# A change to a kernel

A Trainium2 kernel in Tile. Each change is traced through the code before it is run; then its result is given, and at the end why.

## The inputs

From the reference program:

~~~python
D_MODEL = 1024
BATCH = 1
SEQ = 1024
DEPTH = 2
CHUNK = 64
Q_BLOCK = 128
N_MIXERS = 2
N_A = (DEPTH + 1) // 2
N_B = DEPTH // 2
MLA_HEADS = 8
MLA_NOPE = 128
MLA_ROPE = 64
MLA_V = 128
MLA_Q_RANK = 384
MLA_KV_RANK = 256
MLA_IN = MLA_Q_RANK + MLA_KV_RANK + MLA_ROPE
ROPE_THETA = 10000.0
DIFF_HEADS = 8
DIFF_HEAD_DIM = 64
DIFF_V = 2 * DIFF_HEAD_DIM
DIFF_IN = 3 * DIFF_HEADS * 2 * DIFF_HEAD_DIM
D_FF = -(-8 * D_MODEL // (3 * 256)) * 256
ALPHA = (2 * DEPTH) ** 0.25
BETA = (8 * DEPTH) ** -0.25
LN_EPS = 1e-5
RMS_EPS = 1e-6
NEG_BIG = -1e30
kernel_name = "hybrid_mla_diffattn_deepnorm_encoder"
_drawn_inputs = setup_inputs
def setup_inputs(seed: int = 0) -> dict:
    key = jax.random.key(seed)
    ks = jax.random.split(key, 24)
    n = jax.random.normal
    f = jnp.float32
    d = D_MODEL
    return {
        "x": n(ks[0], (BATCH, SEQ, d), f),
        "mla_w_in": n(ks[1], (N_A, d, MLA_IN), f) * d ** -0.5,
        "mla_g_q": 1.0 + 0.02 * n(ks[2], (N_A, MLA_Q_RANK), f),
        "mla_g_kv": 1.0 + 0.02 * n(ks[3], (N_A, MLA_KV_RANK), f),
        "mla_w_uq": n(ks[4], (N_A, MLA_Q_RANK, MLA_HEADS * (MLA_NOPE + MLA_ROPE)), f) * MLA_Q_RANK ** -0.5,
        "mla_w_ukv": n(ks[5], (N_A, MLA_KV_RANK, MLA_HEADS * (MLA_NOPE + MLA_V)), f) * MLA_KV_RANK ** -0.5,
        "mla_w_o": n(ks[6], (N_A, MLA_HEADS * MLA_V, d), f) * (MLA_HEADS * MLA_V) ** -0.5 * BETA,
        "diff_w_in": n(ks[7], (N_B, d, DIFF_IN), f) * d ** -0.5,
        "diff_lam_q1": 0.1 * n(ks[8], (N_B, DIFF_HEAD_DIM), f),
        "diff_lam_k1": 0.1 * n(ks[9], (N_B, DIFF_HEAD_DIM), f),
        "diff_lam_q2": 0.1 * n(ks[10], (N_B, DIFF_HEAD_DIM), f),
        "diff_lam_k2": 0.1 * n(ks[11], (N_B, DIFF_HEAD_DIM), f),
        "diff_g_sub": 1.0 + 0.02 * n(ks[12], (N_B, DIFF_V), f),
        "diff_w_o": n(ks[13], (N_B, DIFF_HEADS * DIFF_V, d), f) * (DIFF_HEADS * DIFF_V) ** -0.5 * BETA,
        "ln_mix_g": 1.0 + 0.02 * n(ks[14], (DEPTH, d), f),
        "ln_mix_b": 0.02 * n(ks[15], (DEPTH, d), f),
        "ffn_w_gu": n(ks[16], (DEPTH, d, 2 * D_FF), f) * d ** -0.5,
        "ffn_w_down": n(ks[17], (DEPTH, D_FF, d), f) * D_FF ** -0.5 * BETA,
        "ln_ffn_g": 1.0 + 0.02 * n(ks[18], (DEPTH, d), f),
        "ln_ffn_b": 0.02 * n(ks[19], (DEPTH, d), f),
    }
def setup_inputs(seed=0):
    import zlib
    import numpy as np
    out = dict(_drawn_inputs(seed))
    spreads = {}
    factors = {'mla_g_q': 8.0, 'mla_g_kv': 8.0, 'diff_lam_k1': 8.0, 'diff_lam_q2': 8.0, 'diff_g_sub': 8.0}
    for name, (base, spread) in spreads.items():
        noise = np.random.default_rng([zlib.crc32(name.encode()), seed]).standard_normal(out[name].shape)
        drawn = base * np.exp(spread * noise) if base else spread * noise
        out[name] = __import__('jax').numpy.asarray(drawn.astype(out[name].dtype))
    for name, factor in factors.items():
        out[name] = (out[name] * factor).astype(out[name].dtype)
    return out
~~~

## The kernel

This version passes the check below. Parts that the changes do not touch are left out, as marked.

~~~python
import itertools
import math
from contextlib import ExitStack
import concourse.bass as bass
import concourse.tile as tile
from concourse import mybir
from concourse._compat import with_exitstack
F32 = mybir.dt.float32
F32R = mybir.dt.float32r
AF = mybir.ActivationFunctionType
ALU = mybir.AluOpType
PSUM = bass.MemoryType.PSUM
DRAM = bass.MemoryType.DRAM
P = 128
S = 1024
D = 1024
NTB = S // P
KD = D // P
H = 8
# ... lines 20 to 26 left out
ALPHA = 4.0 ** 0.25
LN_EPS = 1e-5
RMS_EPS = 1e-6
MLA_SCALE = float(192.0 ** -0.5)
LAMBDA_INIT = 0.8 - 0.6 * math.exp(-0.3)
BIGF = 3.0e38
PS_BUFS = (4, 2, 2)
# ... lines 34 to 39 stand in the diff
    tc: tile.TileContext,
    x,
    xt_in,
    w_in_a,
    w_a1,
    w_a2,
# ... lines 46 to 53 stand in the diff
    lam_k2,
    g_sub,
    w_o_b,
    ln_mix_g,
    ln_mix_b,
    w_gu,
# ... lines 60 to 69 left out
):
    nc = tc.nc
    V, A, G, T = nc.vector, nc.scalar, nc.gpsimd, nc.tensor
# ... lines 73 to 79 left out
    wp = ctx.enter_context(tc.tile_pool(name="wp", bufs=3))
    big = ctx.enter_context(tc.tile_pool(name="big", bufs=5))
    ps, ps_bufs, ps_stack = None, None, None
    def banks(name, bufs):
# ... lines 84 to 87 left out
        ps = ps_stack.enter_context(tc.tile_pool(name=name, bufs=1, space=PSUM, reuse_waits="tile"))
    banks("ps0", PS_BUFS_A)
    dr = ctx.enter_context(tc.tile_pool(name="dr", bufs=1, space=DRAM))
# ... lines 91 to 94 left out
    def f32(t):
        return t.bitcast(F32)
    def big_tile(name, dt=F32R):
        return big.tile([P, 2, 1024], dt, tag="big", name=name)
    def ps_s(name):
        return ps.tile([P, 512], F32, tag="s", bufs=ps_bufs[0], name=name)
    def ps_m(name):
        return ps.tile([P, 512], F32, tag="m", bufs=ps_bufs[1], name=name)
    def ps_t(name):
# ... lines 104 to 108 left out
    def load_w(src, cols, name, hi=None, lo=None, eng=None, raw=None, ins=False):
        if raw is None:
            raw = wp.tile([P, 1024], F32, tag="wr", bufs=2, name=f"r_{name}")
        nc.sync.dma_start(raw[:, :cols], src)
        if hi is None:
            hi = wp.tile([P, 1024], F32R, tag="wh", name=f"h_{name}")
            lo = wp.tile([P, 1024], F32R, tag="wl", name=f"l_{name}")
        A.copy(hi[:, :cols], raw[:, :cols])
        j = (eng or G).tensor_tensor(lo[:, :cols], raw[:, :cols], f32(hi[:, :cols]), ALU.subtract)
        return (hi, j.ins) if ins else (hi, lo)
    def mm3(ps_out, pairs):
        n = len(pairs)
        for i, (lh, ll, rh, rl) in enumerate(pairs):
            T.matmul(ps_out, lh, rh, start=(i == 0), stop=False)
            T.matmul(ps_out, lh, rl, start=False, stop=False)
            T.matmul(ps_out, ll, rh, start=False, stop=(i == n - 1))
    def tr(ps_out, in_):
        T.transpose(ps_out, in_, ident)
# ... lines 127 to 130 left out
    def behind(i, j):
        tc.add_manual_dep(
            i, j.name,
            mybir.DependencyInfo(mybir.DependencyClass.NoSync, mybir.DependencyReason.DATA),
            reason="kept in program order",
        )
    def layer_norm(z, sums, junk, y, g, b, name, dst, n=1):
        nmu = small(f"nmu_{name}", 2)
        V.tensor_scalar(nmu[:, 0:1], sums[:, 0:1], sums[:, 1:2], -1.0 / (32 * D), ALU.add, ALU.mult)
        V.tensor_scalar(nmu[:, 1:2], sums[:, 0:1], sums[:, 1:2], -1.0 / D, ALU.add, ALU.mult)
        ssq = small(f"ssq_{name}", 2)
        squares = [
            A.activation(
                junk[i], z[:, i * 512:(i + 1) * 512], AF.Square,
                bias=nmu[:, 0:1], scale=1.0 / 32, accum_out=ssq[:, i:i + 1],
# ... lines 146 to 148 left out
        centred = V.scalar_tensor_tensor(y, z, nmu[:, 1:2], g, ALU.add, ALU.mult)
        ve = small(f"ve_{name}")
        V.tensor_scalar(ve, ssq[:, 0:1], ssq[:, 1:2], LN_EPS, ALU.add, ALU.add)
        rs = small(f"rs_{name}")
        scaled = G.tensor_tensor(rs, ve, mhalf[:, 0:1], ALU.pow)
        for i in range(n):
            c = slice(i * D // n, (i + 1) * D // n)
# ... lines 156 to 178 stand in the diff
        nb = 1 if n <= 512 else 2
        w = n // nb
        l = lp.tile([P, 1024], F32, tag="l", name=f"l_{name}")
        mx = BIGF
        for b in range(nb):
            s = ps_s(f"s_{name}_{b}")
            ks = slice(b * w, (b + 1) * w)
            for j, (lh, rh) in enumerate(q_pass):
                T.matmul(s[:, :w], lh, rh[:, ks], start=(j == 0), stop=(j == len(q_pass) - 1))
            bv = s_bias[:, 896 - P * i + b * w:896 - P * i + (b + 1) * w]
            m = small(f"mx_{name}_{b}")
            V.tensor_tensor_reduce(l[:, ks], s[:, :w], bv, -scale, mx, ALU.add, ALU.min, m)
            mx = m
        sm = small(f"sm_{name}")
        ends["exp"] = A.activation(l[:, :n], l[:, :n], AF.Exp, bias=mx, scale=-1.0, accum_out=sm).ins
# ... lines 194 to 196 left out
    def transpose_block(ptp, pts, l, i, name):
        qc = (i % 2) * P
        for jq in range(i // 4 + 1):
            nj = min(4, i + 1 - 4 * jq)
            pt = ps_t(f"pt_{name}_{jq}")
# ... lines 202 to 204 left out
            for jp in range(2 * jq, 2 * jq + (nj + 1) // 2):
                n = min(2, i + 1 - 2 * jp)
                if i % 2 == 0:
                    pts[jp] = tuple(
                        ptp.tile([P, 2, 256], F32R, tag=f"pt{c}", name=f"pt{c}_{name}_{jp}") for c in "hl"
                    )
                src = pt[:, (jp % 2) * 256:(jp % 2) * 256 + n * P].rearrange("p (j q) -> p j q", j=n)
# ... lines 212 to 214 left out
    def pv_group(pts, g, v_of, name):
        po = ps_o(f"o_{name}")
        nj = 2 * g + 2
        for j in range(nj):
            hi, lo = pts[j // 2]
            vh, vl = v_of(j)
            c = slice(P, 256) if j == nj - 1 else slice(0, 256)
            first, last = j == 0, j == nj - 1
            for a, b, st, sp_ in ((vh, hi, first, False), (vh, lo, False, False), (vl, hi, False, last)):
                T.matmul(po[:, c], a, b[:, j % 2, c], start=st, stop=sp_, skip_group_check=True)
        return po
    def attention(score, turn, mix, fill, la, hp):
        blocks = [(h, i) for h in range(H - 1) for i in range(NTB)] + [(H - 1, i) for i in LAST_ORDER]
        for fn in fill.get(-1, ()):
# ... lines 229 to 242 left out
    def out_proj(side, w_o, o_dram, x_src, x_dst, lng, lnb, xo):
        with tc.tile_pool(name="op0", bufs=2, side=side, reuse_waits="tile") as pool:
# ... lines 245 to 258 left out
                raw = wp.tile([P, 1024], F32, tag="wr", bufs=2, name=f"r_wo0_{h}")
# ... lines 260 to 302 left out
    class OutProj:
        HEADS = H - 2
        def __init__(self, side, w_dr, o_dram, o_here, x_src, x_dst, scale):
            self.st = ExitStack()
            self.pool = self.st.enter_context(tc.tile_pool(name="op1", bufs=2, side=side, reuse_waits="tile"))
# ... lines 308 to 350 left out
        def split(self, tb, hs, o):
            oh, ol = (t[:, hs] for t in self.oh[tb])
            A.activation(oh, o, AF.Copy, scale=self.scale)
            V.scalar_tensor_tensor(ol, o, self.scale, f32(oh), ALU.mult, ALU.subtract)
        def product(self, tb, nh, heads, stop):
            if (tb, nh) not in self.m:
                where = ps_t if (nh and tb not in LAST_ORDER[:2]) or (tb, heads[0]) == (LAST_ORDER[1], self.HEADS) else ps_m
# ... lines 358 to 384 left out
        def rest(self, lng, lnb, xo):
# ... lines 386 to 402 left out
    def raw_x(y, xo, tb, name):
        c = slice((tb % 4) * P, (tb % 4) * P + P)
        pvs = []
        for kh in range(2):
            pt = ps_s(f"xTp_{name}_{kh}")
            for k in range(4):
                tr(pt[:, k * P:(k + 1) * P], y[:, (4 * kh + k) * P:(4 * kh + k + 1) * P])
            pv = pt.rearrange("p (k t) -> p k t", k=4)
            pvs.append(pv)
            if tb >= 4:
                hi, lo = (t[:, :, c] for t in xo[kh, 0])
                A.copy(hi, pv)
                V.tensor_tensor(lo, pv, f32(hi), ALU.subtract)
                A.copy(xo["r", kh, 0][:, :, c], pv)
        if tb < 4:
            b11, b12, b21, b22 = (xo["r", k, t][:, :, c] for k in range(2) for t in range(2))
            V.tensor_tensor(b12, pvs[0], b11, ALU.subtract)
            A.copy(b22, pvs[1])
            V.tensor_tensor(b11, b22, pvs[0], ALU.subtract)
            V.tensor_tensor(b21, b21, pvs[1], ALU.subtract)
            V.tensor_tensor(b21, b21, b12, ALU.add)
    def new_x(pools, name):
        xo = {}
        for kh in range(2):
            xo[kh, 0] = [
                pools[0].tile([P, 4, 512], F32R, tag=f"x{p}{kh}", name=f"x{p}{kh}_{name}", bufs=1) for p in "hl"
            ]
        for tag, pool, keys in (("ra", pools[1], ((1, 0), (1, 1))), ("rb", pools[2], ((0, 0), (0, 1)))):
            for kh, th in keys:
                xo["r", kh, th] = pool.tile([P, 4, 512], F32, tag=tag, name=f"xr{kh}{th}_{name}", bufs=2)
        return xo
    def split(dst, src, eng):
        hi, lo = dst
# ... lines 436 to 441 stand in the diff
        where = wp if tag in ("wh", "wl") else pool
        t = where.tile([P, 2, 512], F32R, tag=tag, name=f"op_{name}", bufs=6 if pool is where else 3)
        turns["last"] = split((t[:, 0], t[:, 1]), src, eng)
        return t
    def swap(side):
        return "left" if side == "right" else "right"
    def ffn(side, xo, xst, pending, layer, x_src, x_dst, lng, lnb, next_x, spare=()):
        nm = f"f{layer}"
        h_dr = [dr.tile([7, P, 4, 512], F32, name=f"h_dr{layer}_{g}") for g in range(3)]
        xst[2].close()
        st = ExitStack()
# ... lines 453 to 458 stand in the diff
        pg_dr = dr.tile([npre // 2, P, 4, 512], F32, name=f"pg_dr{layer}")
        def p1g0(n):
            t, i = (tmp[n], 2) if n in tmp and n > 1 else (pg[n // 2], 2 * (n % 2))
            return t[:, i], t[:, i + 1]
        def product(o, w, x, first):
            for k in range(4):
                kc = slice(k * P, (k + 1) * P)
                for a, b in ((0, 0), (0, 1), (1, 0)):
                    T.matmul(
                        o, w[:, a, kc], x[b][:, k, :], start=(first and k == 0 and (a, b) == (0, 0)),
                        stop=(k == 3 and a == 1), skip_group_check=True,
                    )
        def load(n):
            if n in r or n >= NFF:
                return
            r[n] = big_tile(f"gr{layer}_{n}", F32).rearrange("p a (b c) -> p (a b) c", b=2)
            nc.sync.dma_start(r[n], w_gu[layer, order[n]])
# ... lines 476 to 478 left out
            t = wp.tile([P, 2, 512], F32, tag="wr", name=f"gp{layer}_{n}", bufs=2)
# ... lines 480 to 482 left out
        begun = set()
        def prepare(n, pr):
# ... lines 485 to 498 left out
                s3 = wp.tile([P, 2, 512], F32, tag="wr", name=f"s3_{layer}_{n}", bufs=2)[:, 0]
                V.tensor_tensor(s3, a22, a11, ALU.subtract)
            src, eng = {
# ... lines 502 to 555 left out
        def activations(n, u2, u3, p1, g0):
            j, kh = n // 2, n % 2
# ... lines 558 to 578 left out
        for n in range(4):
            load_pre(n, G if n < 2 else V)
# ... lines 581 to 585 left out
        gates(2)
        r11, r12, r21, r22 = (xo["r", k, t] for k, t in ((0, 0), (0, 1), (1, 0), (1, 1)))
        xs = {}
        for key, where in (("t2", pool), ("t1", pool), ("b22", pool), ("t3", pool), ("t4", pool4)):
            xs[key] = [
                where.tile([P, 4, 512], F32R, tag=f"{key}{p}", name=f"{key}{p}_{nm}") for p in "hl"
# ... lines 592 to 597 stand in the diff
        ahead = 4
        for k in range(4):
            part("t1", k, r12, V)
        load_pre(4, V)
        for k in range(4):
            part("b22", k, r22, V)
# ... lines 604 to 606 left out
        for u in stream[:2]:
            prepare(*u)
        for k in range(4):
            V.tensor_tensor(r22[:, k], r22[:, k], r12[:, k], ALU.subtract)
            part("t2", k, r22, V)
        for u in stream[2:ahead]:
            prepare(*u)
        for k in range(4):
            part("t3", k, r11, V)
        for k in range(4):
            part("t4", k, r21, V)
        for i, u in enumerate(stream):
# ... lines 619 to 626 stand in the diff
        st = ExitStack()
        pool = st.enter_context(tc.tile_pool(name=f"fd{layer}", bufs=1, side=side, reuse_waits="tile"))
        stx = ExitStack()
        poolh = stx.enter_context(tc.tile_pool(name=f"fh{layer}", bufs=2, side=swap(side), reuse_waits="tile"))
        poolx = stx.enter_context(tc.tile_pool(name=f"fx{layer}", bufs=1, side=swap(side), reuse_waits="tile"))
        z, sums = {}, {}
        lo_half, hi_half = slice(0, 512), slice(512, 1024)
        groups = ((0, 4), (4, 8), (8, 11))
        tags = ("wh", "o", "wl", "o")
        tt = {
            j: poolx.tile([P, 2, 512], F32, tag=f"tt{j}", name=f"tt{layer}_{j}")
            for j in (range(11) if swap(side) == "left" else reversed(range(11)))
        }
        chain, in_order, banks_read = [], [], []
        def load_down(dst, src):
            i = nc.sync.dma_start(dst, src).ins
# ... lines 643 to 654 left out
        def w_block(kh, cs, name):
            for gi, (j0, j1) in enumerate(groups):
                r = big_tile(f"rw{layer}_{name}_{gi}", F32).rearrange("p a (b c) -> p (a b) c", b=2)
                src = w_dn[layer, 11 * kh + j0:11 * kh + j1, :, cs].rearrange("f p c -> p f c")
# ... lines 659 to 661 left out
        def unit(src, name, eng=G, tags=tags):
# ... lines 663 to 706 left out
        def added(half, cs, o, tb, acc=None, scale=1.0):
# ... lines 708 to 712 left out
        def finish(tb, junk, y=None):
# ... lines 714 to 721 left out
        for tb in range(4):
            z[tb] = pool.tile([P, D], F32, tag="zd", name=f"z{layer}_{tb}", bufs=4)
        hs, ws = from_h(0, "1"), b11()
        with tc.high_priority(100):
            hs, ws = (itertools.chain([next(x) for _ in range(early)], x) for x in (hs, ws))
        x4, y4 = accumulators("x", "x"), accumulators("y", "y")
        whole(x4, hs, ws, True)
        for tb in range(4, 8):
# ... lines 730 to 733 left out
        hs = from_h(3, "5")
        hs = itertools.chain([next(hs)], hs)
        for tb in (4, 5, 6, 7, 0, 1, 2, 3):
# ... lines 737 to 764 left out
        new, rest, normed = None, [], []
        if next_x is None:
            hs, ws = [], []
            for h, w in zip(from_h(2, "4", late=True), t4()):
                hs.append(h)
                ws.append(w)
                for t in range(2):
                    step(y4[t], h, w, t, False, len(hs) == 11)
            stx.close()
            last(0)
            last(1)
            for t in range(2, 4):
                for j in range(11):
                    step(y4[t], hs[j], ws[j], t, False, j == 10)
                last(t)
        else:
            gb = big_tile(f"gb_{nm}", F32)
            for i, src in enumerate((lng, lnb)):
                nc.gpsimd.dma_start(gb[:, i], src.partition_broadcast(P))
            whole(y4, from_h(2, "4", ("o",)), t4(), False)
            stx.close()
# ... lines 786 to 792 stand in the diff
                y = yb[t // 2][:, t % 2]
                V.scalar_tensor_tensor(
                    y[:, lo_half], z[t][:, lo_half], 1.0, y4[t], ALU.mult, ALU.add, accum_out=sums[t][:, 0:1]
                )
                A.copy(y[:, hi_half], z[t][:, hi_half])
            for t in range(4):
                y = yb[t // 2][:, t % 2]
                normed.append(layer_norm(
# ... lines 801 to 812 stand in the diff
    lat2 = [big_tile("ck_hi"), krp.tile([P, 2, S], F32R, tag="cklo", name="ck_lo")]
    kr1, kr2 = lat2[0][:, 1], lat2[1][:, 1]
    def lat(p, k, t0, n):
        if k < 4:
            return lat4[p][t0 // 512][:, k, t0 % 512:t0 % 512 + n]
        return lat2[p][:, 0, t0:t0 + n]
    early = ast.enter_context(tc.tile_pool(name="a1e", bufs=1))
    ba, cos, sin = (early.tile([P, S], F32, tag=n, name=n) for n in ("ba", "cos", "sin"))
    with tc.tile_pool(name="a0", bufs=2, side="right") as pool:
        xs, win = {}, []
        def load_x(tb, k0=0, k1=KD):
# ... lines 824 to 833 left out
        def load_w_in(k, n=1):
            hi = pool.tile([P, 704], F32R, tag=f"wih{k}", name=f"wih{k}", bufs=1)
            lo = pool.tile([P, 704], F32R, tag=f"wil{k}", name=f"wil{k}", bufs=1)
            raw = pool.tile([P, 704], F32, tag="wraw", name=f"wraw{k}", bufs=5)
# ... lines 838 to 856 left out
        with tc.issue_after(third):
            kt = pool.tile([P, NTB, P], F32, tag="kt", name="kt", bufs=1)
# ... lines 859 to 861 left out
        def project(tbs):
            ms = [(ps_m(f"hq{tb}"), ps_t(f"hk{tb}")) for tb in tbs]
            for k in range(KD):
                kc = slice(k * P, (k + 1) * P)
                wh, wl = win[k]
# ... lines 867 to 904 left out
        done = []
# ... lines 906 to 913 left out
        for tb, cn in done:
# ... lines 915 to 920 left out
        t = wp.tile([P, 5, 64], F32, tag="wr", name="lv", bufs=2)
        for i, src in enumerate((lam_q1, lam_k1, lam_q2, lam_k2)):
# ... lines 923 to 930 left out
    with ast as st:
        pool = st.enter_context(tc.tile_pool(name="a1", bufs=2, reuse_waits="tile"))
        vp = st.enter_context(tc.tile_pool(name="a1v", bufs=12, side="right", reuse_waits="tile"))
        lp = st.enter_context(tc.tile_pool(name="a1l", bufs=4, side="right", reuse_waits="tile"))
        ptp = st.enter_context(tc.tile_pool(name="a1p", bufs=5, side="right", reuse_waits="tile"))
        for t, src in ((cos, c_cos), (sin, c_sin), (ba, c_bias_a)):
            nc.sync.dma_start(t, src)
        vt, qr, qn, kn, wts, lt, pts = {}, {}, {}, {}, {}, {}, {}
# ... lines 939 to 961 left out
        def values(pr, tb):
# ... lines 963 to 969 left out
            vh = vp.tile([P, 256], F32R, tag="vh", name=f"vh{pr}_{tb}")
            vl = vp.tile([P, 256], F32R, tag="vl", name=f"vl{pr}_{tb}")
# ... lines 972 to 974 left out
        def q_nope(h, hf):
            if hf == 0:
                wts["h", h] = load_w(w_a1[h], 640, f"wa1_{h}")
            wh, wl = wts["h", h]
# ... lines 979 to 982 left out
            qh = pool.tile([P, 512], F32R, tag="qh", name=f"qh{h}_{hf}", bufs=3)
            ql = pool.tile([P, 512], F32R, tag="ql", name=f"ql{h}_{hf}", bufs=3)
# ... lines 985 to 987 left out
        def k_nope(h, hf):
            wh, wl = wts["h", h]
            if hf == 0:
                kn[h] = tuple(pool.tile([P, S], F32R, tag=f"kn{p}", name=f"kn{p}_{h}") for p in range(2))
            kh, kl = kn[h]
            t0 = hf * 512
            hs = slice(t0, t0 + 512)
# ... lines 995 to 999 left out
        def score_a(h, i):
            hf, c = i // 4, slice((i % 4) * P, (i % 4) * P + P)
# ... lines 1002 to 1012 left out
        def mix_a(h, g):
            hc = slice((h % 2) * P, (h % 2) * P + P)
            po = pv_group(pts.pop((h, g)), g, lambda j: tuple(v[:, hc] for v in vt[h // 2, j]), f"a{h}_{g}")
            ob = vp.tile([P, 256], F32, tag="ob", name=f"ob{h}_{g}", bufs=2)
# ... lines 1017 to 1019 left out
        def at(slot, fn, *args):
            fill.setdefault(slot, []).append(lambda: fn(*args))
        for fn, args in ((q_rope, (0, 0)), (q_nope, (0, 0)), (k_nope, (0, 0))):
            at(-1, fn, *args)
        for slot, tbs in ((0, (0, 1)), (2, (2, 3)), (3, (4, 5)), (4, (6, 7))):
# ... lines 1025 to 1029 left out
        for h in range(1, H):
            b = 8 * (h - 1)
            if h % 2 == 0:
                at(b + 2, q_rope, h // 2, 0)
                for slot, tb in ((3, 0), (4, 1), (6, 2), (7, 3), (8, 4), (8, 5), (9, 6), (11, 7)):
                    at(b + slot, values, h // 2, tb)
                at(b + 7, q_rope, h // 2, 1)
            at(b + 1, q_nope, h, 0)
            at(b + 2, k_nope, h, 0)
            at(b + (6 if h < H - 1 else 4), q_nope, h, 1)
            at(b + (7 if h < H - 1 else 5), k_nope, h, 1)
        at(12, constants)
        attention(score_a, turn_a, mix_a, fill, 2, (0, 0))
    banks("ps2", PS_BUFS)
    def x_pools(name, side):
        stacks = [ExitStack() for _ in range(3)]
        pools = [
            x.enter_context(tc.tile_pool(name=f"{n}{name}", bufs=1, side=side, reuse_waits="tile"))
# ... lines 1048 to 1058 stand in the diff
        cs = slice(c * 512, c * 512 + 512)
# ... lines 1060 to 1134 stand in the diff
            (q2, ql), k = q_slot[h, i // 4], kt[h % 2]
            (l0, r0), (l1, r1) = [
                softmax_block(
                    lp,
                    [(t[:, m * 512:m * 512 + 512][:, c], k[:, m]) for t in (q2, ql)],
                    bb, i, float(2.0 ** -(h + 1)), f"b{h}_{i}_{m}",
                )
                for m in range(2)
            ]
            G.tensor_scalar(l1[:, :n], l1[:, :n], r1, nlam, ALU.mult, ALU.mult)
            V.scalar_tensor_tensor(l0[:, :n], l0[:, :n], r0, l1[:, :n], ALU.mult, ALU.add)
            lt[h, i] = l0
# ... lines 1147 to 1154 stand in the diff
        def last_rows(tb):
            return ob[:, :, tb * P:(tb + 1) * P]
        def norm_b(h, g0=0, g1=4):
            t = lp.tile([P, S], F32, tag="l", name=f"sq{h}_{g0}")
            sqs[h, g0] = [(t[:, (g - g0) * 256:min(g + 2, g1) * 256 - g0 * 256],
                           o_rows(h, g, min(2, g1 - g))) for g in range(g0, g1, 2)]
            for sq, o in sqs[h, g0]:
                A.activation(sq, o, AF.Square)
        def norm_b2(h, g0=0, g1=4):
            parts = []
            for i, (sq, o) in enumerate(sqs.pop((h, g0))):
                m = ps_s(f"ms{h}_{g0}_{i}")[:, :sq.shape[1]]
                T.matmul(m, ones, sq, start=True, stop=True)
                parts.append((sq, o, m))
            for r, _, m in parts:
                A.activation(r, m, AF.Ln, bias=eps_rms, scale=1.0)
            for r, o, _ in parts:
                A.activation(r, r, AF.Exp, scale=-0.5)
                G.tensor_tensor(o, o, r, ALU.mult)
            if h < H - 2:
                for g in range(g0, g1):
                    nc.sync.dma_start(o_dr[1][g][h], o_rows(h, g))
        fill = {}
        def at(slot, fn, *args):
            fill.setdefault(slot, []).append(lambda: fn(*args))
# ... lines 1180 to 1209 stand in the diff
        at(8 * H - 6, norm_b, H - 1, 3, 4)
        at(8 * H - 5, norm_b2, H - 1, 3, 4)
        at(8 * H - 4, norm_b, H - 1, 2, 3)
        at(8 * H - 3, norm_b2, H - 1, 2, 3)
# ... lines 1214 to 1219 stand in the diff
        at(b, begin_out)
        for slot, what, args in (
            (3, "early", (first, (0, 1))), (4, "early", (first, (2, 3))), (5, "early", (first, (4, 5))),
            (8, "early", (second, tuple(range(H - 2)))), (9, "late", (first,)),
        ):
            at(b + slot, lambda what, *a: getattr(proj[0], what)(*a), what, *args)
# ... lines 1226 to 1228 left out
    xo, stacks = x_pools("m1", "left")
    pending = proj[0].rest(ln_mix_g[1], ln_mix_b[1], xo)
    banks("ps4", PS_BUFS)
    ffn("right", xo, stacks, pending, 1, xs_dr[2], out, ln_ffn_g[1], ln_ffn_b[1], None)
    ps_stack.close()
def kernel(**inputs):
    import numpy as np
    import concourse.bacc as bacc
    from concourse.bass_utils import run_bass_kernel_spmd
    a = {k: np.asarray(v) for k, v in inputs.items()}
    f = np.float32
    def cc(v):
        return np.ascontiguousarray(v)
    w_uq = a["mla_w_uq"][0].reshape(NQ, P, H, 192)
    w_ukv = a["mla_w_ukv"][0].reshape(NKV, P, H, 256)
    w_a1 = np.concatenate(
        [
            w_uq[..., :128].transpose(2, 1, 0, 3).reshape(H, P, NQ * P),
            w_ukv[..., :128].transpose(2, 1, 0, 3).reshape(H, P, NKV * P),
        ],
        axis=2,
    )
# ... lines 1251 to 1261 stand in the diff
    ang = np.arange(S, dtype=f)[:, None] * inv[None, :]
    cos, sin = np.cos(ang).astype(f), np.sin(ang).astype(f)
    c_cos = np.concatenate([cos.T] * 4, axis=0)
    c_sin = np.concatenate([sin.T, -sin.T] * 2, axis=0)
    c_krope = np.concatenate([cos, cos, -sin, sin], axis=1).reshape(NTB, P, P).transpose(1, 0, 2)
    p = np.arange(P)[:, None]
    c = np.arange(S)[None, :]
    masked = (p < 64) & (c >= 960)
    c_bias_a = np.where(masked, f(-1e30), f(0.0)).astype(f)
    c_bias_b = np.where(masked, f(-1e30), -np.abs(896 + p - c).astype(f)).astype(f)
    arrays = {
        "x": a["x"].reshape(S, D),
        "xt": cc(a["x"].reshape(NTB, P, KD, P).transpose(0, 3, 2, 1)).reshape(NTB, P, D),
        "w_in_a": a["mla_w_in"].reshape(KD, P, 704),
        "w_a1": w_a1,
        "w_a2": w_a2,
# ... lines 1278 to 1285 stand in the diff
        "lam_k2": a["diff_lam_k2"].reshape(64),
        "g_sub": a["diff_g_sub"].reshape(P, 1),
        "w_o_b": a["diff_w_o"].reshape(H, P, D),
        "ln_mix_g": a["ln_mix_g"],
        "ln_mix_b": a["ln_mix_b"],
        "w_gu": w_gu,
        "w_dn": a["ffn_w_down"].reshape(2, NFF, P, D),
        "ln_ffn_g": a["ln_ffn_g"],
        "ln_ffn_b": a["ln_ffn_b"],
        "c_ident": np.eye(P, dtype=f),
# ... lines 1296 to 1303 left out
    for name, v in arrays.items():
        v = cc(v)
        dram[f"in_{name}"] = v
        args.append(nc.dram_tensor(f"in_{name}", v.shape, mybir.dt.from_np(v.dtype), kind="ExternalInput").ap())
    args.append(nc.dram_tensor("out_0_dram", (S, D), F32, kind="ExternalOutput").ap())
# ... lines 1309 to 1312 left out
~~~

## The check

Each version is built for the chip and then run in the instruction-level simulator with its race detector on. The run must end, and the outputs must be finite and agree with the reference within bounds. A version can fail by a data race, a semaphore race, a deadlock, NaN or inf, wrong values, a read of memory that it has not written, or a refusal by the build. The simulator fills memory that was never written with NaN and refuses most reads of bytes that still belong to an earlier tile. Tile gives a tile its slot at its first write; tiles of one tag take their slots in the order in which the code first writes them, while other ready work may be reordered; a deadlock over slots is found when the kernel is built.

## Change 1, to the kernel above

~~~diff
--- before.py
+++ after.py
@@ -34,6 +34,10 @@
 PS_BUFS_A = (2, 3, 3)
 PS_BUFS_B = (3, 2, 2, 1)
 LAST_ORDER = (6, 7, 4, 5, 2, 3, 0, 1)
+UNITS = tuple(u for pr in range(H // 2) for u in (("qk", 2 * pr), ("v", pr), ("qk", 2 * pr + 1)))
+NU = len(UNITS)
+PER = 3
+V_SLOTS = ((0, 5, 1, 2), (3, 5, 4, 0), (1, 3, 2, 5), (4, 3, 0, 1))
 @with_exitstack
 def trunk(
     ctx: ExitStack,
@@ -46,8 +50,8 @@
     g_q,
     g_kv,
     w_o_a,
-    w_b_qk,
-    w_b_v,
+    w_b,
+    w_b_raw,
     lam_q1,
     lam_k1,
     lam_q2,
@@ -156,23 +160,6 @@
             V.scalar_tensor_tensor(y[:, c], y[:, c], rs, b[:, c], ALU.mult, ALU.add)
             nc.sync.dma_start(dst[:, c], y[:, c])
         return squares[0].ins, centred.ins, scaled.ins
-    def to_xT(y, xT, tb, name, where):
-        hf, c = tb // 4, (tb % 4) * P
-        for kq in range(0, KD, 4):
-            pt = where[kq // 4](f"xTp_{name}_{kq}")
-            for k in range(4):
-                tr(pt[:, k * P:(k + 1) * P], y[:, (kq + k) * P:(kq + k + 1) * P])
-            pv = pt.rearrange("p (k t) -> p k t", k=4)
-            hi = xT[0][hf][:, kq:kq + 4, c:c + P]
-            lo = xT[1][hf][:, kq:kq + 4, c:c + P]
-            A.copy(hi, pv)
-            V.tensor_tensor(lo, pv, f32(hi), ALU.subtract)
-    def new_xT(pool, name):
-        t = {
-            (p, hf): pool.tile([P, KD, 512], F32R, tag=f"xT{p}{hf}", name=f"xT{p}{hf}_{name}")
-            for hf in range(2) for p in range(2)
-        }
-        return [[t[p, hf] for hf in range(2)] for p in range(2)]
     ends = {}
     def softmax_block(lp, q_pass, s_bias, i, scale, name):
         n = (i + 1) * P
@@ -436,6 +423,7 @@
         A.copy(hi, src)
         return eng.tensor_tensor(lo, src, f32(hi), ALU.subtract).ins
     turns = {"op": 0}
+    aside = []
     def op_unit(src, eng, name, tags=("wh", "wl"), pool=None):
         tag = tags[turns["op"] % len(tags)]
         turns["op"] += 1
@@ -453,6 +441,7 @@
         pool = st.enter_context(tc.tile_pool(name=f"ff{layer}", bufs=1, side=side, reuse_waits="tile"))
         pool4 = st.enter_context(tc.tile_pool(name=f"ft{layer}", bufs=1, side=swap(side), reuse_waits="tile"))
         pool_a = xst[3]
+        aside.append(pool4)
         order = [j + 11 * i for j in range(NFF // 2) for i in range(2)]
         npre = 6
         r, tmp, ops, acc, hp, pg = {}, {}, {}, {}, {}, {}
@@ -592,6 +581,7 @@
             ]
         def part(key, k, src, eng):
             split([t[:, k] for t in xs[key]], src[:, k], eng)
+        all_spare, spare = spare, list(spare)
         stream = [(n, pr) for n in range(2) for pr in "53"]
         for n in range(NFF):
             stream += [(n, pr) for pr in ("674" if n < 2 else "67543" if n < npre else "1627543")]
@@ -619,8 +609,8 @@
             if i + ahead < len(stream):
                 prepare(*stream[i + ahead])
             consume(*u)
-            if i % 5 == 0 and 40 <= i < 40 + 5 * len(spare):
-                spare[i // 5 - 8]()
+            while spare and (len(all_spare) - len(spare) + 1) * 120 <= (i - 16) * len(all_spare):
+                spare.pop(0)()
         st.close()
         for i in (1, 0):
             xst[i].close()
@@ -786,7 +776,7 @@
             new = next_x()
             with tc.high_priority(60):
                 for t in range(4, 8):
-                    to_xT(z[t], new, t, f"{nm}_{t}", (ps_s, ps_s))
+                    raw_x(z[t], new, t, f"{nm}_{t}")
             yb = [big_tile(f"y_{nm}_{i}", F32) for i in range(2)]
             junk = wp.tile([P, 2, 512], F32, tag="wr", name=f"junk_{nm}", bufs=2)
             for t in range(4):
@@ -801,12 +791,16 @@
                     y, sums[t], [junk[:, 0], junk[:, 1]], y, gb[:, 0], gb[:, 1], f"{nm}_{t}",
                     x_dst[t * P:(t + 1) * P, :],
                 ))
-                rest.append(lambda t=t, y=y: to_xT(y, new, t, f"{nm}_{t}", (ps_t, ps_s)))
+                rest.append(lambda t=t, y=y: raw_x(y, new, t, f"{nm}_{t}"))
         st.close()
         return new, rest, normed
     o_dr = [[dr.tile([H, P, 256], F32, name=f"o_dr{l}_{g}") for g in range(4)] for l in range(2)]
     wo_dr = [dr.tile([P, 2, D], F32, name=f"wo_dr{h}") for h in range(H)]
     xs_dr = [dr.tile([S, D], F32, name=f"xs_dr{l}") for l in range(3)]
+    ws_dr = [dr.tile([4, P, 4, P], F32, name=f"ws_dr{u}") for u in range(NU)]
+    x_dr = {p: dr.tile([P, 4, 2, 512], F32, name=f"x_dr{p}") for p in "1267453"}
+    p1_dr = [dr.tile([P, 512], F32, name=f"p1_dr{u}") for u in range(PER, 2 * PER)]
+    qk_dr = [[dr.tile([P, S], F32, name=f"qk_dr{h}_{i}") for i in range(2)] for h in range(H)]
     lat4 = [[big_tile(f"c{p}{hf}").rearrange("p a (b t) -> p (a b) t", b=2) for hf in range(2)] for p in range(2)]
     ast = ExitStack()
     krp = ast.enter_context(tc.tile_pool(name="krp", bufs=1))
@@ -1048,11 +1042,16 @@
             for x, n in zip(stacks, ("xo", "xa", "xb"))
         ]
         return new_x(pools, name), stacks + [pools[1]]
-    xst, wts = ExitStack(), {}
+    xst, rst, xop = ExitStack(), ExitStack(), []
     def next_x():
         pool = xst.enter_context(tc.tile_pool(name="xp0", bufs=1, side="right", reuse_waits="tile"))
-        wts["v", 0] = [load_w(w_b_v[0, kh], 1024, f"wbv0_{kh}") for kh in range(2)]
-        return new_xT(pool, "f0")
+        xop.extend(pool.tile([P, 4, 2, 512], F32R, tag=f"xop{i}", name=f"xop{i}") for i in range(2))
+        pool = rst.enter_context(tc.tile_pool(name="xr0", bufs=1, side="right", reuse_waits="tile"))
+        new = {(kh, 0): [xop[kh][:, :, p] for p in range(2)] for kh in range(2)}
+        for kh in range(2):
+            for th in range(2):
+                new["r", kh, th] = pool.tile([P, 4, 512], F32, tag=f"r{kh}{th}", name=f"xb{kh}{th}")
+        return new
     xo, stacks = x_pools("m0", "right")
     pending = out_proj("left", w_o_a, o_dr[0], x, xs_dr[0], ln_mix_g[0], ln_mix_b[0], xo)
     def split_wo(h, c):
@@ -1060,75 +1059,128 @@
         raw = wp.tile([P, 1024], F32, tag="wr", name=f"pwo{h}_{c}", bufs=2)[:, :512]
         nc.sync.dma_start(raw, w_o_b[h][:, cs])
         nc.sync.dma_start(wo_dr[h][:, :, cs], f32(op_unit(raw, V, f"pwo{h}_{c}")))
-    xT, rest, normed = ffn(
+    def combine(u, k):
+        t = aside[-1].tile([P, 4, P], F32, tag="ws", name=f"ws{u}_{k}", bufs=2)
+        nc.sync.dma_start(t, w_b_raw[u, k])
+        G.tensor_tensor(t[:, 3], t[:, 2], t[:, 3], ALU.add)
+        G.tensor_tensor(t[:, 2], t[:, 0], t[:, 2], ALU.subtract)
+        G.tensor_tensor(t[:, 0], t[:, 3], t[:, 0], ALU.subtract)
+        G.tensor_tensor(t[:, 1], t[:, 1], t[:, 0], ALU.subtract)
+        nc.sync.dma_start(ws_dr[u][k], t)
+    xo, rest, normed = ffn(
         "left", xo, stacks, pending, 0, xs_dr[0], xs_dr[1], ln_ffn_g[0], ln_ffn_b[0], next_x,
-        [lambda h=h, c=c: split_wo(h, c) for h in range(H) for c in range(2)],
+        [fn for u in range(NU) for fn in (
+            *(lambda u=u, k=k: combine(u, k) for k in range(4)),
+            *(lambda i=i: split_wo(i // 2, i % 2) for i in range(u * 2 * H // NU, (u + 1) * 2 * H // NU)),
+        )],
     )
     banks("ps3", PS_BUFS_B)
     with ExitStack() as st:
-        lp = st.enter_context(tc.tile_pool(name="b1l", bufs=5, reuse_waits="tile"))
         pool = st.enter_context(tc.tile_pool(name="b1", bufs=2, reuse_waits="tile"))
-        ptp = st.enter_context(tc.tile_pool(name="b1p", bufs=4, reuse_waits="tile"))
+        ws_st = ExitStack()
+        ws = ws_st.enter_context(tc.tile_pool(name="w0", bufs=1, reuse_waits="tile"))
         bb = pool.tile([P, S], F32, tag="bb", name="bb", bufs=1)
         nc.sync.dma_start(bb, c_bias_b)
         vt, lt, pts, sqs, q_slot = {}, {}, {}, {}, {}
-        qt = [big_tile(f"bq{j}") for j in range(2)]
-        kt = [big_tile(f"bk{j}") for j in range(2)]
-        ob = big_tile("bo", F32)
-        q_hi = [qt[0][:, 0], qt[0][:, 1], qt[1][:, 0]]
-        q_lo = [qt[1][:, 1]] + [pool.tile([P, S], F32R, tag=f"ql{j}", name=f"ql{j}", bufs=1) for j in range(2)]
-        for ql in q_lo:
-            for mp in range(2):
-                b = slice(64 - mp * 64, 128 - mp * 64)
-                z = bb[b, :512]
-                i = G.tensor_tensor(ql[b, mp * 512:mp * 512 + 512], z, z, ALU.subtract).ins
-                behind(i, normed[-1][2])
-        def values_b(pr, tb):
-            if ("v", pr) not in wts:
-                wts["v", pr] = [load_w(w_b_v[pr, kh], 1024, f"wbv{pr}_{kh}") for kh in range(2)]
-            w = wts["v", pr]
-            hf, c = tb // 4, slice((tb % 4) * P, (tb % 4) * P + P)
-            m = ps_m(f"bv{pr}_{tb}")
-            mm3(m[:, :256], [
-                (xT[0][hf][:, k, c], xT[1][hf][:, k, c],
-                 w[k // 4][0][:, (k % 4) * 256:(k % 4) * 256 + 256],
-                 w[k // 4][1][:, (k % 4) * 256:(k % 4) * 256 + 256])
-                for k in range(KD)
-            ])
-            vh = pool.tile([P, 256], F32R, tag="vh", name=f"bvh{pr}_{tb}", bufs=10)
-            vl = pool.tile([P, 256], F32R, tag="vl", name=f"bvl{pr}_{tb}", bufs=10)
-            i = A.copy(vh, m[:, :256])
-            j = V.tensor_tensor(vl, m[:, :256], f32(vh), ALU.subtract)
-            vt[pr, tb] = (vh, vl)
-            return i.ins, j.ins
-        def proj_b(h, which, hf):
-            if (which, h) not in wts:
-                wts[which, h] = load_w(w_b_qk[h, which], 1024, f"wb{h}_{which}")
-            wh, wl = wts[which, h]
+        ql_t = [pool.tile([P, S], F32R, tag=f"ql{j}", name=f"ql{j}", bufs=1) for j in range(2)]
+        src_t, low, wops, slots = {}, {}, {}, {"n": 0}
+        def out_of(u, c, t, tile):
+            kind, i = UNITS[u]
+            if kind == "qk":
+                nc.sync.dma_start(qk_dr[i][c][:, (1 - t) * 512:(2 - t) * 512], tile)
+                return
+            h = 2 * i + c
+            m = ps_m(f"vT{h}_{t}")
+            for j in range(4):
+                tr(m[:, j * P:(j + 1) * P], tile[:, j * P:(j + 1) * P])
+            n = V_SLOTS[i][2 * c + t]
+            v = (pool if n < 5 else vx).tile([P, 2, 512], F32R, tag=f"v{n}", name=f"v{h}_{t}", bufs=1)
+            split((v[:, 0], v[:, 1]), m, V)
+            vt[h, 1 - t] = v
+        def w_op(u, p):
+            raw = ws.tile([P, 4, P], F32, tag="rw", name=f"rw{u}_{p}", bufs=3)
+            if p in "124":
+                src = w_b[u, :, {"1": 0, "2": 1, "4": 3}[p]].rearrange("p (k c) -> p k c", k=4)
+            else:
+                src = ws_dr[u][:, :, {"6": 0, "3": 1, "7": 2, "5": 3}[p]].rearrange("k p c -> p k c")
+            nc.sync.dma_start(raw, src)
+            wops[u, p] = op_unit(raw.rearrange("p k c -> p (k c)"), G, f"b{u}_{p}")
+        def stage(tag, u):
+            return ws.tile([P, 512], F32, tag=tag, name=f"{tag}_{u}", bufs={"s0": slots["s0"], "s2": 3, "ct": 2}[tag])
+        def multiply(u, p):
+            w, x = wops.pop((u, p)), xop[src_t[p]]
+            m = ps_m(f"bp{u}_{p}")
+            for k in range(4):
+                kc = slice(k * P, (k + 1) * P)
+                for a, b in ((0, 0), (0, 1), (1, 0)):
+                    T.matmul(m, w[:, a, kc], x[:, k, b, :], start=(k == 0 and a == b), stop=(k == 3 and a == 1))
+            if p == "1":
+                low[u, 0] = stage("s0", u)
+                A.copy(low[u, 0], m)
+                if u >= PER and u < 2 * PER:
+                    nc.sync.dma_start(p1_dr[u - PER], low[u, 0])
+                return
+            if p == "6" and PER <= u < 2 * PER:
+                low[u, 0] = stage("s0", u)
+                nc.sync.dma_start(low[u, 0], p1_dr[u - PER])
+            s0 = low[u, 0]
+            if p == "2":
+                c = stage("ct", u)
+                V.tensor_tensor(c, s0, m, ALU.add)
+                out_of(u, 0, 0, c)
+            elif p == "6":
+                V.tensor_tensor(s0, s0, m, ALU.add)
+            elif p == "7":
+                low[u, 2] = stage("s2", u)
+                V.tensor_tensor(low[u, 2], s0, m, ALU.add)
+            elif p == "4":
+                c = stage("ct", u)
+                V.tensor_tensor(c, low[u, 2], m, ALU.add)
+                out_of(u, 1, 0, c)
+            elif p == "5":
+                V.tensor_tensor(low[u, 2], low[u, 2], m, ALU.add)
+                V.tensor_tensor(s0, s0, m, ALU.add)
+                out_of(u, 1, 1, low.pop((u, 2)))
+            else:
+                V.tensor_tensor(s0, s0, m, ALU.add)
+                out_of(u, 0, 1, low.pop((u, 0)))
+        def place(p):
+            src_t[p] = slots["n"] % 2
+            slots["n"] += 1
+            return xop[src_t[p]]
+        def fetch(p):
+            x = place(p).bitcast(F32)
+            for k in range(4):
+                nc.sync.dma_start(x[:, k], x_dr[p][:, k])
+        def form(p):
+            x = place(p)
+            for k in range(4):
+                if p == "6":
+                    t = ws.tile([P, 512], F32, tag="tt", name=f"t2_{k}", bufs=1)
+                    V.tensor_tensor(t, xo["r", 1, 1][:, k], xo["r", 0, 1][:, k], ALU.subtract)
+                else:
+                    t = xo["r", *{"7": (0, 0), "4": (1, 0), "5": (0, 1), "3": (1, 1)}[p]][:, k]
+                split((x[:, k, 0], x[:, k, 1]), t, V)
+                nc.sync.dma_start(x_dr[p][:, k], f32(x[:, k]))
+        def fetch_qk(h, which, hf):
+            raw = wp.tile([P, 2, 512], F32, tag="wr", name=f"rq{h}_{which}_{hf}", bufs=2)
             hs = slice(hf * 512, hf * 512 + 512)
-            m = ps_m(f"bp{h}_{which}_{hf}")
-            mm3(m, [(wh[:, k * P:k * P + P], wl[:, k * P:k * P + P], xT[0][hf][:, k, :], xT[1][hf][:, k, :])
-                    for k in range(KD)])
-            sc = float(2.0 ** (h + 1) / 8.0)
+            src = qk_dr[h][which].rearrange("(m p) t -> p m t", m=2)[:, :, hs]
+            for a in (slice(0, 64), slice(64, 128)):
+                nc.sync.dma_start(raw[a], src)
             if which == 0:
+                sc = float(2.0 ** (h + 1) / 8.0)
                 j = 2 * h + (hf if h < H - 1 else 1 - hf)
                 q2, ql = q_slot[h, hf] = q_hi[j % 3], q_lo[j % 3]
-                for mp in range(2):
-                    a = slice(mp * 64, mp * 64 + 64)
-                    b = slice(64 - mp * 64, 128 - mp * 64)
-                    qh = q2[:, mp * 512:mp * 512 + 512]
-                    A.activation(qh[a], m[a, :], AF.Copy, scale=sc)
-                    V.scalar_tensor_tensor(
-                        ql[a, mp * 512:mp * 512 + 512], m[a, :], sc, f32(qh[a]), ALU.mult, ALU.subtract
-                    )
-                    nc.gpsimd.dma_start(qh[b], qh[a])
+                A.activation(q2, raw.rearrange("p m t -> p (m t)"), AF.Copy, scale=sc)
+                a = slice(0, 64)
+                V.scalar_tensor_tensor(
+                    ql[a], raw[a].rearrange("p m t -> p (m t)"), sc, f32(q2[a]), ALU.mult, ALU.subtract
+                )
             else:
-                for mp in range(2):
-                    a = slice(mp * 64, mp * 64 + 64)
-                    b = slice(64 - mp * 64, 128 - mp * 64)
-                    k = kt[h % 2][:, mp]
-                    A.copy(k[a, hs], m[a, :])
-                    V.tensor_tensor(k[b, hs], m[a, :], f32(k[a, hs]), ALU.subtract)
+                k, b = kt[h % 2][:, :, hs], slice(64, 128)
+                A.copy(k, raw)
+                G.tensor_tensor(k[b], raw[b], f32(k[b]), ALU.subtract)
         def score_b(h, i):
             c = slice((i % 4) * P, (i % 4) * P + P)
             n = (i + 1) * P
@@ -1147,8 +1199,10 @@
         def turn_b(h, i):
             transpose_block(ptp, pts.setdefault((h, i // 2), {}), lt.pop((h, i)), i, f"b{h}_{i}")
         def mix_b(h, g):
-            hc = slice((h % 2) * P, (h % 2) * P + P)
-            po = pv_group(pts.pop((h, g)), g, lambda j: tuple(v[:, hc] for v in vt[h // 2, j]), f"b{h}_{g}")
+            po = pv_group(
+                pts.pop((h, g)), g,
+                lambda j: tuple(vt[h, j // 4][:, p, (j % 4) * P:(j % 4) * P + P] for p in range(2)), f"b{h}_{g}",
+            )
             V.tensor_copy(o_rows(h, g), po[:, :256])
         def o_rows(h, g, n=1):
             return ob[:, h % 2, g * 256:(g + n) * 256]
@@ -1180,30 +1234,76 @@
         def table():
             tc.keep_in_program_order(A.add_instruction(mybir.InstLoadActFuncSet(
                 name=nc.get_next_instruction_name(), act_func_set_id=6, engine=mybir.EngineType.Activation)))
-        def first_values():
-            for tb in range(4, 8):
-                out_of_banks = values_b(0, tb)
-                if tb < 7:
-                    for i, j in zip(normed[tb - 3], out_of_banks):
-                        behind(i, j)
-        at(-1, first_values)
-        at(-1, rest[0])
-        at(-1, proj_b, 0, 0, 1)
-        for tb in range(4):
-            for fn in rest[tb + 1:tb + 2]:
-                at(-1, fn)
-            at(-1, values_b, 0, tb)
-        at(-1, proj_b, 0, 0, 0)
-        at(-1, proj_b, 0, 1, 0)
-        at(-1, proj_b, 0, 1, 1)
+        order = "1267453"
+        later = [(p, range(PER, 2 * PER)) for p in order[2:]]
+        for us in (range(2 * PER, 3 * PER), range(3 * PER, NU - 1), range(NU - 1, NU)):
+            later += [(p, us) for p in order]
+        groups = [(p, range(2 * PER)) for p in "12"] + [(p, range(PER)) for p in order[2:]] + later
+        stream = [(u, p) for p, us in groups for u in us]
+        slots["s0"] = 2 * PER
+        begun = {"w": 0, "u": 0, "g": 0}
+        ahead = 3
+        def advance(n=1):
+            for _ in range(n):
+                i = begun["u"]
+                while begun["w"] < min(len(stream), i + ahead + 1):
+                    w_op(*stream[begun["w"]])
+                    begun["w"] += 1
+                u, p = stream[i]
+                if u == groups[begun["g"]][1][0]:
+                    begun["g"] += 1
+                    if len(order) <= begun["g"] < len(groups):
+                        fetch(groups[begun["g"]][0])
+                multiply(u, p)
+                begun["u"] += 1
+        src_t["1"], src_t["2"], slots["n"] = 0, 1, 2
+        advance(3)
+        rest[0]()
+        advance(2)
+        rest[1]()
+        advance(2)
+        rest[2]()
+        advance(2)
+        rest[3]()
+        for p in "12":
+            for k in range(4):
+                nc.sync.dma_start(x_dr[p][:, k], f32(xop[src_t[p]][:, k]))
+        advance(3)
+        for p in order[2:-1]:
+            form(p)
+            advance(PER)
+        form(order[-1])
+        rst.close()
+        vst = ExitStack()
+        vx = vst.enter_context(tc.tile_pool(name="vx", bufs=1, side="right", reuse_waits="tile"))
+        advance(PER)
+        ws_st.close()
+        qt = [big_tile(f"bq{j}") for j in range(2)]
+        kt = [big_tile(f"bk{j}").rearrange("p a t -> p a t") for j in range(2)]
+        ob = big_tile("bo", F32)
+        q_hi = [qt[0][:, 0], qt[0][:, 1], qt[1][:, 0]]
+        q_lo = [qt[1][:, 1]] + ql_t
+        for ql in q_lo:
+            z = bb[64:128]
+            G.tensor_tensor(ql[64:128], z, z, ALU.subtract)
+        lp = st.enter_context(tc.tile_pool(name="b1l", bufs=5, reuse_waits="tile"))
+        ptp = st.enter_context(tc.tile_pool(name="b1p", bufs=4, reuse_waits="tile"))
+        ws_st = ExitStack()
+        ws = ws_st.enter_context(tc.tile_pool(name="w1", bufs=1, reuse_waits="tile"))
+        slots["s0"] = 3
+        at(-1, advance, PER)
+        for which, hf in ((0, 0), (1, 0), (0, 1), (1, 1)):
+            at(-1, fetch_qk, 0, which, hf)
         at(-1, table)
+        for s0, s1, n in (
+            (0, 8, 6), (8, 10, 6), (10, 24, 15), (24, 26, 6), (26, 40, 10), (40, 42, 4), (42, 51, 7),
+        ):
+            for i in range(s1 - s0):
+                at(s0 + i, advance, (i + 1) * n // (s1 - s0) - i * n // (s1 - s0))
         for h in range(1, H):
             b = 8 * (h - 1)
-            for j, slot in enumerate((2, 3, 5, 6) if h < H - 1 else (1, 2, 3, 5)):
-                at(b + slot, proj_b, h, j // 2, j % 2 if h < H - 1 else 1 - j % 2)
-            if h % 2 == 0:
-                for slot, tb in ((1, 0), (3, 1), (6, 2), (7, 3), (8, 4), (9, 5), (10, 6), (13, 7)):
-                    at(b + slot, values_b, h // 2, tb)
+            for j, slot in enumerate((2, 3, 5, 6) if h < H - 1 else (3, 3, 4, 5)):
+                at(b + slot, fetch_qk, h, j % 2, j // 2 if h < H - 1 else 1 - j // 2)
         for h in range(H - 1):
             at(8 * h + 9, norm_b, h)
             at(8 * h + 10, norm_b2, h)
@@ -1214,6 +1314,8 @@
         first, second = LAST_ORDER[:2]
         proj = []
         def begin_out():
+            ws_st.close()
+            vst.close()
             xst.close()
             proj.append(OutProj("right", wo_dr, o_dr[1], last_rows, xs_dr[1], xs_dr[2], gs))
         b = 8 * (H - 1) - 2
@@ -1251,11 +1353,14 @@
     rope = w_uq[..., 128:].reshape(NQ, P, H // 2, 128).transpose(2, 1, 0, 3).reshape(H // 2, P, NQ * P)
     uv = w_ukv[..., 128:].reshape(NKV, P, H // 2, 256).transpose(2, 1, 0, 3).reshape(H // 2, P, NKV * 256)
     w_a2 = np.concatenate([rope, uv], axis=2)
-    wd = a["diff_w_in"][0].reshape(KD, P, 3, H, 128)
-    w_b_qk = cc(wd[:, :, :2].transpose(3, 2, 1, 0, 4)).reshape(H, 2, P, KD * P)
-    w_b_v = (
-        wd[:, :, 2].reshape(2, 4, P, H // 2, 256).transpose(3, 0, 2, 1, 4).reshape(H // 2, 2, P, 1024)
-    )
+    wd = a["diff_w_in"][0].reshape(2, 4, P, 3, H, P)
+    w_u = np.stack([
+        np.stack([wd[:, :, :, 0, i], wd[:, :, :, 1, i]] if kind == "qk"
+                 else [wd[:, :, :, 2, 2 * i], wd[:, :, :, 2, 2 * i + 1]])
+        for kind, i in UNITS
+    ])
+    w_b = cc(w_u.transpose(0, 4, 1, 2, 3, 5)).reshape(NU, P, 4, 512)
+    w_b_raw = cc(w_u.transpose(0, 3, 4, 1, 2, 5)).reshape(NU, 4, P, 4, P)
     gu = a["ffn_w_gu"].reshape(2, 2, 4, P, 2, NFF, P)
     w_gu = gu.transpose(0, 5, 3, 4, 1, 2, 6).reshape(2, NFF, P, 4, 512)
     inv = (f(10000.0) ** (-np.arange(0, ROPE, 2, dtype=f) / f(ROPE))).astype(f)
@@ -1278,8 +1383,8 @@
         "g_q": a["mla_g_q"].reshape(RQ),
         "g_kv": a["mla_g_kv"].reshape(RKV),
         "w_o_a": a["mla_w_o"].reshape(H, P, D),
-        "w_b_qk": w_b_qk,
-        "w_b_v": w_b_v,
+        "w_b": w_b,
+        "w_b_raw": w_b_raw,
         "lam_q1": a["diff_lam_q1"].reshape(64),
         "lam_k1": a["diff_lam_k1"].reshape(64),
         "lam_q2": a["diff_lam_q2"].reshape(64),
~~~

### Trace

1. Hunks, in order.
 - Constants: `UNITS` (12 units), `NU`, `PER`, `V_SLOTS`.
 - `w_b`/`w_b_raw` replace `w_b_qk`/`w_b_v`.
 - `to_xT` and `new_xT` go; `raw_x` serves the callers of `to_xT`.
 - `aside` exports `pool4` of ffn.
 - The `spare` pacing is rewritten.
 - New DRAM tiles: `ws_dr`, `x_dr`, `p1_dr`, `qk_dr`.
 - `next_x` makes `xop` (2 tiles of 16 KiB) and `xr0` (4 of 8 KiB).
 - `combine` uses tag `ws` in `pool4`.
 - The layer-B projection becomes seven products per unit, with pools w0/w1, tags `rw`, `s0`, `s2`, `ct`, `tt`, and `v0`..`v5`.
 - `fetch_qk` fills the q and k tiles.
 - New fill slots; new closes in `begin_out`; host layouts.

2. Algebra of the inputs. For tb>=4 `raw_x` stores B11, B21 (late tokens). For tb<4, b12 = B12−B11, b22 = B22, b11 = B22−B12, b21 = B21−B22+B12−B11. `form` takes "7" from (0,0), "4" from (1,0), "5" from (0,1), "3" from (1,1), and "6" as b22−b12. These are T3, −T4, T1, B22 and T2 of Winograd's scheme.

3. Algebra of the weights. `combine` gives t3 = A21+A22, t2 = A11−A21, t0 = S1−A11, t1 = A12−S2. The map "6":0, "3":1, "7":2, "5":3 picks S2, S4, S3, S1. In `w_b`, index 2c+kh makes 0, 1, 3 equal A11, A12, A22. The host transposes (0,4,1,2,3,5) and (0,3,4,1,2,5) of (u,c,kh,k,p,col) give exactly [NU,P,4,512] and [NU,4,P,4,P].

4. Sums. C11 = P1+P2 at "2". U2 = P1+P6. U3 = U2+P7. C21 = U3+P4, plus because T4 is negated. At "5" s2 gives C22 and s0 gives U4; "3" gives C12. `out_of(u, c, t)` writes columns `(1 - t) * 512`, and t=0 holds late tokens in `raw_x`, so the halves agree. The values are right.

5. Accumulation flags: pairs (0,0),(0,1),(1,0) per k. `start=(k == 0 and a == b)` is true once, `stop` at k=3, a=1. The Trainium skill's PSUM page wants the first matmul alone to clear the bits; it does. Each product fills one 512-column bank.

6. Does the stream reach its end? "1" and "2" over six units are 12 items; 3+2+2+2+3 = 12. Four forms with `advance(3)` and one more end order[2:]. `later` has 15+21+14+7 = 57; the fills give 3+6+6+15+6+10+4+7 = 57. `begun["g"]` reaches `len(groups)` on the last one-unit group, after which nothing indexes it.

7. Could `fetch` overwrite a source still in use? "6" goes to xop[0] after all "1" products, and x_dr["1"], x_dr["2"] are saved first. "7" takes 1, "4" 0, "5" 1, "3" 0. At the first item of "3", groups[7] ("6") is fetched into 1, last used by "5". Alternation holds from there, with the current group always in the other tile. Each x_dr[p] has a writer: the "12" loop or `form`.

8. Staging tiles. In w0 `s0` has 6 slots for units 0–5. Units 3–5 save P1 to `p1_dr` and reload it at "6" in w1, where `s0` has 3. "2" for those units reads the w0 tile, still live. `s2` has 3 slots and each batch has at most 3 units. In-flight weight operands number 4 against 3+3 `wh`/`wl` slots. Backward dependences only.

9. Value slots, all of bufs=1: is there a cycle? Head 0 has 0,5; head 1 has 1,2; head 2 has 3,5; head 3 has 4,0; head 4 has 1,3; head 5 has 2,5; head 6 has 4,3; head 7 has 0,1. Unit 4 "5" at slot 8 rewrites v0, read until mix(0,3). That mix may be written slightly later, as the body of `attention` is left out. Its inputs are earlier values and head 0's scores, with PSUM tags s, t, o; it needs none of the `m` banks held by the waiting split. Unit 7 "2" at slot 14 rewrites v1 under head 1; head 1's q and k come from `qk_dr`, complete before. Unit 10 "2" at slot 30 rewrites v4 under head 3, whose q and k were finished by slot 9. Each wait clears by work that does not need the waiting split.

10. Is `qk_dr` written before it is read? Units 3, 5 end at slot 9, head 2 fetches at 10. Units 6, 8 end at 25, head 4 at 26. Unit 9 ends at 41, head 6 at 42. Unit 11 ends at 50, head 7 at 51. Head 0, 1 units end in w0.

11. q and k forms. Both partition halves of `raw` get the same 64 rows. k holds hi below and lo above; q2 holds hi twice; ql holds lo below and zero above. The zeros come from `bb[64:128]`, loaded and finite (−1e30 sits only in p<64), and later writes touch only `slice(0, 64)`. The two matmuls give hh+hl and lh. Head h's hf1 write at b+5 replaces head h−1's hf0 q, whose last block is at b+3. For head 7, hf0 at slot 52 replaces head 6's hf0, ended at 51.

12. Engine legality: Pool ops see only SBUF (`combine`, the zeros, k lo, weight lo). Every Vector op has at most one PSUM input. DMAs touch SBUF and DRAM only. `tr` moves fp32 128-blocks into one bank.

13. Pools. Right: xp0, xr0, then xr0 closed, vx opened; `begin_out` closes vst then xst. Left: b1, w0 closed, then lp, ptp, w1, and w1 closes first. `v5` is first written in the last `advance(PER)`, after `vx` exists.

14. Space in attention: b1 keeps 4+8+20 KiB; w1 adds 6+6+6+4 = 22 KiB, while the right side falls from 64 to 36. Less in all. In ffn 0, `ws` adds 4 KiB to `pool4`; the tiles of some other open pools are left out, so that total cannot be formed.

15. Pacing: the 64 spare tasks end at i=136, and the stream has 4+6+20+112 = 142 items, so `pool4` is still open at the last `combine`. `ws_dr` is whole before `w_op` reads it. The removed `behind` edges were NoSync ordering only; Tile keeps the data waits.

16. Weighing: no fault found on the printed lines. The riskiest accesses are the bufs=1 value slots, closed by step 9, and the 4 KiB of `ws`, which cannot be summed. A pass is expected; if not, a refusal for space or a slot deadlock comes first.

Verdict before the run: it passes the check (chance of passing: 77 in 100).

### Result

The version passed the check.

## Why change 1 passed

A near version produced NaN or inf:

~~~text
NonfiniteError: qk_dr6_0_134 has 65536 nan elements, 100%
~~~

From that version to this one (the hunks that bear on the fault; 6 others are left out):

~~~diff
--- before.py
+++ after.py
@@ -1234,11 +1236,11 @@
                 name=nc.get_next_instruction_name(), act_func_set_id=6, engine=mybir.EngineType.Activation)))
         order = "1267453"
-        done = [(u, p) for p in "12" for u in range(2 * PER)] + [(u, p) for p in order[2:] for u in range(PER)]
-        later = [(u, p) for p in order[2:] for u in range(PER, 2 * PER)]
-        for g in range(2, NU // PER):
-            later += [(u, p) for p in order for u in range(g * PER, (g + 1) * PER)]
-        stream = done + later
+        later = [(p, range(PER, 2 * PER)) for p in order[2:]]
+        for us in (range(2 * PER, 3 * PER), range(3 * PER, NU - 1), range(NU - 1, NU)):
+            later += [(p, us) for p in order]
+        groups = [(p, range(2 * PER)) for p in "12"] + [(p, range(PER)) for p in order[2:]] + later
+        stream = [(u, p) for p, us in groups for u in us]
         slots["s0"] = 2 * PER
-        begun = {"w": 0, "u": 0}
+        begun = {"w": 0, "u": 0, "g": 0}
         ahead = 3
         def advance(n=1):
@@ -1288,14 +1292,16 @@
         ws = ws_st.enter_context(tc.tile_pool(name="w1", bufs=1, reuse_waits="tile"))
         slots["s0"] = 3
-        at(-1, advance, 3)
+        at(-1, advance, PER)
         for which, hf in ((0, 0), (1, 0), (0, 1), (1, 1)):
             at(-1, fetch_qk, 0, which, hf)
         at(-1, table)
-        n, left = 8 * (H - 2) - 3, len(later) - 3
-        for s_ in range(n):
-            at(s_, advance, (s_ + 1) * left // n - s_ * left // n)
+        for s0, s1, n in (
+            (0, 8, 6), (8, 10, 6), (10, 24, 15), (24, 26, 6), (26, 40, 10), (40, 42, 4), (42, 51, 7),
+        ):
+            for i in range(s1 - s0):
+                at(s0 + i, advance, (i + 1) * n // (s1 - s0) - i * n // (s1 - s0))
         for h in range(1, H):
             b = 8 * (h - 1)
-            for j, slot in enumerate((2, 3, 5, 6) if h < H - 1 else (1, 2, 3, 5)):
+            for j, slot in enumerate((2, 3, 5, 6) if h < H - 1 else (3, 3, 4, 5)):
                 at(b + slot, fetch_qk, h, j % 2, j // 2 if h < H - 1 else 1 - j // 2)
         for h in range(H - 1):
~~~

The risky place is the DRAM hand-off through `qk_dr`: `out_of` must have written a head's half before `fetch_qk` reads it. Tile derives waits from accesses in the order the code makes them, so a read issued before its write gets no wait and finds NaN.

Head 6 is unit 9. Its first fetch, at slot 42, is `(which, hf)` = (0, 0), which reads columns 0 to 511. Those columns are written by `out_of(u, c, t)` with t=1, c=0, at product "3".

In the near version unit 9's "3" stood in a three-unit group, as item 55 of the 57 in `later`. The even spread `(s_ + 1) * left // n` with left 54 and n 45 gives 43*54//45 = 51 by slot 42, plus 3 at slot -1: 54 items. The write was one item late. The 65536 NaN elements equal 128*512, exactly that half, in `qk_dr6_0`.

This version makes units 9 and 10 a group and leaves unit 11 alone (`range(3 * PER, NU - 1), range(NU - 1, NU)`), so unit 9's "3" is item 49. The fill table has issued 3+6+6+15+6+10+4 = 50 items by slot 41. Head 7 is covered too: all 57 are issued by slot 50, and its first fetch is at slot 51. The rule comes from the code and the message.

On a chip. No chip run of this version is shown, and a pass in the simulator leaves that open.

The trace in hindsight. The forecast was right. Step 10 decided it: "Unit 9 ends at 41, … head 6 at 42" is the margin the near version lacked, and its other slots recount correctly. Step 9 has one false number: "Unit 10 "2" at slot 30" should be slot 31, since that product is item 40, 36 items are done by slot 25, and 6*10//14 = 4 is first reached five slots after 26. Its conclusion stands. Step 9 also rested on the left-out body of `attention`, and step 14 left the ffn total open for unprinted tiles. The pass settles the slot deadlock and the space for this build. Step 16 named the `bufs=1` value slots as riskiest, while the shown failure lay in the schedule of step 10.

To carry over. When a projection is spread over fill slots and handed on through DRAM, count for each consumer the items issued before its slot against the index of the last product that writes the half it reads.
